# A change to a kernel

A Trainium2 kernel in raw Bass. Each change is traced through the code before it is run; then its result is given, and at the end why.

## The inputs

From the reference program:

~~~python
D_MODEL = 1024
BATCH = 1
SEQ = 512
DEPTH = 1
N_HEADS = 16
HEAD_DIM = 64
N_KV = 4
GROUP = N_HEADS // N_KV
ROPE_DIM = HEAD_DIM // 4
ROPE_THETA = 500000.0
CMP_BLOCK = 32
CMP_STRIDE = 16
CMP_HIDDEN = 4 * HEAD_DIM
SEL_BLOCK = 64
SEL_TOPK = 16
WINDOW = 512
Q_BLOCK = 128
CONV_DIM = D_MODEL
CONV_WIDTH = 31
D_FF = ((8 * D_MODEL // 3 + 255) // 256) * 256
EPS = 1e-6
SPLIT_SIZES = [N_HEADS * HEAD_DIM] + [N_KV * HEAD_DIM] * 6 + [3 * N_HEADS, CONV_DIM, CONV_DIM, D_MODEL, D_MODEL]
IN_COLS = sum(SPLIT_SIZES)
_first_inputs = first_inputs
_narrow_inputs = first_inputs
POOL_WINDOWS = (2, 4, 8, 16)
N_POOL_GROUPS = 4
POOL_WIDTH = D_MODEL // 2
POOL_GROUP = POOL_WIDTH // N_POOL_GROUPS
POOL_OUT_GROUP = D_MODEL // N_POOL_GROUPS
DN_HEADS = 8
DN_HEAD_DIM = 128
DN_WIDTH = DN_HEADS * DN_HEAD_DIM
CONV_K = 4
CHUNK = 64
D_FF_2 = 4 * D_MODEL
PLE_DIM = 256
LN_EPS = 1e-5
RMS_EPS = 1e-6
L2_EPS = 1e-6
DEEPNORM_ALPHA = (2.0 * DEPTH) ** 0.25
QKV_WIDTH = 3 * DN_WIDTH
def setup_inputs(seed=0):
    out = dict(first_inputs(seed))
    for name, value in second_inputs(seed + 1).items():
        if name != "x":
            out[name + "_2"] = value
    for name, value in third_inputs(seed + 2).items():
        if name != "x":
            out[name + "_3"] = value
    return out
def setup_inputs(seed=0):
    import zlib
    import numpy as np
    out = dict(_drawn_inputs(seed))
    spreads = {}
    factors = {'g_mix_3': 2.69, 'g_pe_3': 19.821, 'sinks_3': 4.763, 'rel_bias_3': 4.497}
    for name, (base, spread) in spreads.items():
        noise = np.random.default_rng([zlib.crc32(name.encode()), seed]).standard_normal(out[name].shape)
        drawn = base * np.exp(spread * noise) if base else spread * noise
        out[name] = __import__('jax').numpy.asarray(drawn.astype(out[name].dtype))
    for name, factor in factors.items():
        out[name] = (out[name] * factor).astype(out[name].dtype)
    return out
~~~

## The kernel

This version passes the check below. Parts that the changes do not touch are left out, as marked.

~~~python
import math
from contextlib import ExitStack
import numpy as np
import concourse.bass as bass
from concourse import mybir
F32 = mybir.dt.float32
F32R = mybir.dt.float32r
I32 = mybir.dt.int32
ALU = mybir.AluOpType
ACT = mybir.ActivationFunctionType
AX = mybir.AxisListType
P = 128
S = 512
D = 1024
KT = D // P
TT = S // P
NH, DH, NKV = 16, 64, 4
GROUP = NH // NKV
TAPS = 31
QK_ORDER = [12, 13, 14, 15, 8, 9, 10, 11, 0, 1, 2, 3, 4, 5, 6, 7]
ROPED = [n for n in QK_ORDER if n < 14]
NCMP = 31
# ... lines 23 to 41 left out
def places(*named):
    at, n = {}, 0
    for name, k in named:
        at[name] = n
        n += k
    return at, n
COLS = {
# ... lines 49 to 54 left out
CONSTS = {
    1: places(("ident", 128), ("ones", 128), ("swap", 128), ("causal", 128), ("cmp_mask", 4 * NCMP), ("cmp_valid", 4),
              ("freq", 1), ("rope_s", 1), ("half_pi", 1)),
    2: places(("ident", 128), ("ones", 128), ("levels", 7 * 128), ("sum", 128), ("half", 128), ("mask", 128),
              ("per_count", 16), ("eps", 1)),
    3: places(("ident", 128), ("ones", 128), ("strict", 128), ("mask_t", 128), ("minus_sum", 128), ("minus_ones", 128), ("turn", 128), ("eps", 1)),
# ... lines 61 to 64 left out
def constants():
    c = np.zeros((3, P, N_CONSTS), np.float32)
    def put(block, name, a):
        a = np.asarray(a, np.float32).reshape(P, -1)
        at = CONSTS[block][0][name]
        c[block - 1, :, at:at + a.shape[1]] = a
    p = np.arange(P)
    k, m = p[:, None], p[None, :]
    for b in (1, 2, 3):
        put(b, "ident", np.eye(P))
# ... lines 75 to 78 left out
    ends = np.arange(NCMP) * 16 + 31
# ... lines 80 to 100 left out
def build(nc, t, out, blocks=(1, 2, 3)):
    ctx = ExitStack()
    FIRST, COUNT, LAST, n_units = plan(blocks)
    with ctx:
# ... lines 105 to 108 left out
        psum = ctx.enter_context(nc.psum_tensor("bank", [P, 8 * 512], F32))
        bank = [psum[:, 512 * i:512 * i + 512] for i in range(8)]
# ... lines 111 to 118 left out
        NC2 = NCMP + 1
        MASKS = 3 * P + TT * NC2 + 2 * NKV * NC2
# ... lines 121 to 134 left out
        def const(block, name, n=1, i=0):
            at = CONSTS[block][0][name] + i
            return cst[:, at:at + n]
        def edge_col(name, k):
            return edge[:, bass.ds(COLS[2][0][name] + k, 1)]
        ident, ones = const(1, "ident", 128), const(1, "ones", 128)
        IDENT_R, CAUSAL_R, CAUSAL_2R = big_r[:, 0:P], big_r[:, P:2 * P], big_r[:, P:3 * P]
        CMP_MASK_R = big_r[:, 3 * P:3 * P + TT * NC2]
        KC_R = big_r[:, 3 * P + TT * NC2:MASKS].rearrange("p (x g n) -> p x g n", x=2, g=NKV)
# ... lines 144 to 155 left out
        at = [MASKS]
        def region(n):
            a = at[0]
            at[0] += n
            assert at[0] <= BIG, at[0]
            return big[:, a:a + n]
        ZW = S + TAPS - 1
        Z = region(KT * ZW).rearrange("p (c t) -> p c t", t=ZW)
        Z_OUT = Z[:, :, TAPS - 1:]
        QUERIES = big_r[:, at[0]:at[0] + 16 * S].rearrange("p (h t) -> p h t", t=S)
        QK = region(16 * S).rearrange("p (c t) -> p c t", t=S)
        V_TOK = region(5 * TT * P).rearrange("p (u t f) -> p u t f", u=5, t=TT)
        GA = X
        TURNED = QK[:, 0:8]
        Q_RAW, K_RAW = X[:, 3], X[:, 4:8]
        def query_parts(h):
            p, o = (h % 2) * DH, (1 - h % 2) * DH
            return QUERIES[p:p + DH, h], QUERIES[o:o + DH, h], (Q_RAW if h < 2 else QK[:, h // 2])[p:p + DH]
        def key_raw(g, branch):
            return by_tile(K_RAW[(g % 2) * DH:(g % 2) * DH + DH, 2 * branch + g // 2])
        SCR = region(4 * S)
        COS, SIN = SCR[:, 0:S], SCR[:, S:2 * S]
        CONV_GATE = QK[:, 8:16]
        SHIFTED_1 = QK[:, 0:8]
        PT = SCR.rearrange("p (b a t) -> p b a t", b=2, a=2)
        PC_ROWS = region(2 * TT * NC2).rearrange("p (h n) -> p h n", h=2)
        PC = PC_ROWS.rearrange("p h (q n) -> p h q n", q=TT)
        PCT = region(2 * P).rearrange("p (b n) -> p b n", b=2)
        VC_T = region(TT * NKV * DH).rearrange("p (q f) -> p q f", q=TT)
        ROWS_3 = region(2 * S).rearrange("p (j n) -> p j n", j=2)
        def probabilities(n, j):
            return tmp[:, 2 * (n % 3) + j] if n % 3 < 2 else ROWS_3[:, j]
        CW2K = region(2 * P).rearrange("p (c d) -> p c d", c=2)
        CW2V = region(2 * DH).rearrange("p (c d) -> p c d", c=2)
        CST = region(4)
        CMP_FACTOR = region(8).rearrange("p (b q) -> p b q", b=2)
        MX = region(4).rearrange("p (b k) -> p b k", b=2)
        SUMS = region(8).rearrange("p (b k) -> p b k", b=4)
        FACTOR = region(4).rearrange("p (b k) -> p b k", b=2)
        HID = stat.rearrange("p a t -> p (a t)")[:, 0:4 * 124].rearrange("p (m c n) -> p m c n", m=2, c=2)
        HID_T = stat[0:124, 1].rearrange("p (m n) -> p m n", m=2)
        BLOCKS = act_f[:, 2 * KT * S:2 * KT * S + 4 * 8 * 124].rearrange("p (m c g n) -> p m c g n", m=2, c=16, g=NKV)
        CW1K = act_f[:, 3 * KT * S:4 * KT * S].rearrange("p (c n) -> p c n", n=256)
        at[0] = 0
        PAD = 3
        QKV = region(24 * (S + PAD)).rearrange("p (c t) -> p c t", t=S + PAD)
        QKV_T = QKV[:, :, PAD:]
        OUT2 = QKV_T[:, 16:24]
        Z_GATE, GATE_B2 = QKV_T[:, 0:8], QKV_T[:, 8:16]
        HT = region(20 * TT * 8).rearrange("p (x q h) -> p x q h", x=20, q=TT)
        BETA, DEC, GC, GL, LNB, LRQ, LRK, LC, S1, S2, GH, BE, EGLC, EGLAST, SPS, SPA, SPU, SPL, SPW, EXA = (HT[:, i] for i in range(20))
        after_heads = at[0]
        U_POOL = region(4 * (S + 16)).rearrange("p (c t) -> p c t", t=S + 16)
        WIN = region(2 * (S + 16)).rearrange("p (c t) -> p c t", t=S + 16)
        BA = region(TT * 16).rearrange("p (q c) -> p q c", q=TT)
        at[0] = after_heads
        YA = region(KT * S).rearrange("p (c t) -> p c t", t=S)
        tile4 = lambda: region(S).rearrange("p (q n) -> p q n", q=TT)
        PROJ = YA
        P_RAW = big[:, at[0]:at[0] + 2 * S].rearrange("p (c t) -> p c t", t=S)
        EMB_2 = big_r[:, at[0]:at[0] + 4 * S].rearrange("p (x c t) -> p x c t", x=2, t=S)
        RING = big[:, at[0] + 4 * S:at[0] + 8 * S].rearrange("p (c t) -> p c t", t=S)
        assert at[0] + 8 * S <= BIG
# ... lines 219 to 227 left out
        RB, QG = spare[:, :, 0:3], spare[:, :, 3]
        ROWS = RB[:, 1]
        head_rows = nc.dram_tensor("head_rows", (8, 3, S), F32, kind="Internal").ap() if 2 in blocks else None
        at[0] = 2 * P
# ... lines 232 to 271 left out
        qk_done, neg_ready, exp_done, tr_done, pt_kept, pv_done, merged = (
            sem(n) for n in ("qk_done", "neg_ready", "exp_done", "tr_done", "pt_kept", "pv_done", "merged"))
# ... lines 274 to 277 left out
        c_scores, c_shifted, c_exp, c_scaled, c_kept = (sem(n) for n in ("c_scores", "c_shifted", "c_exp", "c_scaled", "c_kept"))
# ... lines 279 to 324 left out
        def _(sp):
# ... lines 326 to 334 left out
            sp.dma_start(CW2K, t["cw2k"]).then_inc(params_in, 16)
# ... lines 336 to 346 left out
        def _(pool):
            if 1 in blocks:
                pool.memset(Z[:, :, 0:TAPS - 1], 0.0).then_inc(pad_cleared, 1)
            def low_half(U, u):
                pool.wait_ge(w_hi_ready, U + 1)
                pool.tensor_tensor(w_lo[:, u], raw[:, u].rearrange("p (k n) -> p k n", k=KT),
                                   w_hi[:, u].bitcast(F32), ALU.subtract).then_inc(w_lo_ready, 1)
# ... lines 354 to 357 left out
            def taps_beside(U):
# ... lines 359 to 361 left out
                for k in (KT - 2, KT - 1):
                    product, acc = stat[:, 0], stat[:, 1]
                    for j in range(TAPS):
# ... lines 365 to 371 left out
                        else:
                            pool.tensor_scalar(product, src, w, Z[:, k, 0:1], ALU.mult, ALU.add).then_inc(pool_step, 1)
                            pool.wait_ge(pool_step, (TAPS - 1) * (k - KT + 2) + j)
                            to, done = (acc, conv_tap) if j < TAPS - 1 else (src, conv_done)
                            pool.tensor_tensor(to, acc, product, ALU.add).then_inc(done, 1)
# ... lines 377 to 394 left out
            def decay_arguments(h):
                rows = RB[:, h % 2].rearrange("p x (q n) -> p x q n", q=TT)
                d = rows[:, 2]
# ... lines 398 to 404 left out
                pool.tensor_tensor(d, d, GC[:, :, h:h + 1].to_broadcast([P, TT, P]), ALU.subtract).then_inc(rb_step, 1)
# ... lines 406 to 414 left out
            else:
# ... lines 416 to 452 left out
                for n, (rows, parity, tiles) in enumerate(((slice(DH, P), 0, slice(0, 4)), (slice(DH, P), 0, slice(5, 8, 2)),
# ... lines 454 to 457 left out
                    pool.memset(KEYS3[rows, parity, tiles], 0.0).then_inc(pads_zero, 1)
# ... lines 459 to 465 left out
        def _(a):
            c = Count()
            def link(ins):
                ins.then_inc(act_step, 1)
                a.wait_ge(act_step, c.add("step"))
# ... lines 471 to 481 left out
            def pass_hi(U, u):
                a.wait_ge(mm_done, min(U - 1, FIRST["compress"]))
                n = U - FIRST["compress"]
                a.copy(w_hi[:, u, 0, n:n + 1], ident[:, 0:1]).then_inc(w_hi_ready, 1)
# ... lines 486 to 491 left out
            def rstd(to=1, dst=None, copy=None):
                a.wait_ge(var_ready, c.add("var"))
                link(a.activation(stat[:, 0], stat[:, 0], ACT.Ln))
                if copy is not None:
                    a.activation(copy, stat[:, 0], ACT.Exp, scale=-0.5)
                a.activation(stat[:, to] if dst is None else dst, stat[:, 0], ACT.Exp, scale=-0.5).then_inc(rstd_ready, 1)
# ... lines 498 to 542 left out
            def stage_with_operand(name, block, gain, dst, to=1):
# ... lines 544 to 556 left out
                rstd(to)
# ... lines 558 to 576 left out
            def token_major(name, n, dst, func=lambda k: ACT.Copy, between=lambda k: None, copied=True, whole=False):
                base = c["tok"]
                for k in range(n + 1):
# ... lines 580 to 588 left out
                    if k >= 1:
                        a.wait_ge(tok_tr, base + k)
                        for to, which in dst(k - 1):
                            ins = a.copy(to, bank[6 + (k - 1) % 2].rearrange("p (q n) -> p q n", q=TT)[:, :, which])
# ... lines 593 to 618 left out
            def last_rstd():
                base = c["var"] + 1
                for half, to, total in zip(HALVES, rstd_bank, sum_bank):
# ... lines 622 to 624 left out
                    a.activation(to[:, half], stat[:, 0, half], ACT.Exp, scale=-0.5).then_inc(rstd_ready, 1)
                for half in HALVES:
                    a.activation(stat[:, 1, half], stat[:, 0, half], ACT.Exp, scale=-0.5).then_inc(last_scaled, 1)
# ... lines 628 to 667 left out
            def block_1():
# ... lines 669 to 766 left out
                a.copy(KC_R[:, 0, :, 0:NCMP], bank[6][:, 0:124].rearrange("p (g n) -> p g n", g=NKV)).then_inc(kc_hi_made, 1)
# ... lines 768 to 774 left out
                for q in range(TT):
                    ins = a.copy(VC_T[q * NC2:q * NC2 + NCMP, q], bank[7][0:NCMP, 0:NKV * DH])
# ... lines 777 to 779 left out
                def keep_gate(p, at):
                    a.wait_ge(mm_done, FA + p + 1)
                    a.copy(GA[:, p], at).then_inc(act_read, 1)
# ... lines 783 to 794 left out
                        a.activation(tmp[:, k % 2], Z_OUT[:, k], ACT.Silu, bias=col(1, "conv_nb", k),
                                     scale=col(1, "conv_ng", k)).then_inc(full_made, 1)
                def exps(n):
                    b, kw = n % 2, (head_and_tile(n)[1] + 1) * P
                    a.wait_ge(neg_ready, n + 1)
                    if n >= 3:
                        a.wait_ge(tr_done, n - 2)
                    for j in range(2):
                        a.activation(by_tile(probabilities(n, j)[:, 0:kw]), score_branches(n)[:, j], ACT.Exp, bias=MX[:, b, j:j + 1],
                                     accum_out=SUMS[:, n % 4, j:j + 1]).then_inc(exp_done, 1)
                def scale_rows(n):
                    kw = (head_and_tile(n)[1] + 1) * P
                    a.wait_ge(factor_ready, n + 1)
                    a.wait_ge(exp_done, 2 * n + 2)
                    for j in range(2):
                        rows = probabilities(n, j)[:, 0:kw]
                        a.activation(rows, rows, ACT.Copy, scale=FACTOR[:, n % 2, j:j + 1]).then_inc(p_scaled, 1)
                def keep_pt(n):
                    h, qt = head_and_tile(n)
                    a.wait_ge(tr_done, n + 1)
                    if n >= 2:
                        a.wait_ge(pv_done, n // 2)
                    kw = (qt + 1) * P
                    a.copy(PT[:, n % 2, 0, 0:kw], bank[0][:, 0:kw]).then_inc(pt_kept, 1)
                    if qt == 0:
                        a.copy(PCT[:, h % 2], bank[0][:, P:2 * P]).then_inc(c_kept, 1)
                def compressed_exp(h):
                    a.wait_ge(c_shifted, h + 1)
                    a.activation(PC[:, h % 2, :, 0:NCMP], PC[:, h % 2, :, 0:NCMP], ACT.Exp).then_inc(c_exp, 1)
                compressed_exp(0)
                compressed_exp(1)
                exps(0)
                N = NH * TT
# ... lines 828 to 841 stand in the diff
                        split_hi(FA + 3 + n // 8, (FA + 3 + n // 8) % 2)
                a.wait_ge(lo_made, 2 * KT)
                base = c["centered"]
                split_hi(FIRST["conv_merge_gate"] + 1, (FIRST["conv_merge_gate"] + 1) % 2)
                for k in range(8):
                    U = FIRST["conv_merge_gate"] + k
                    a.wait_ge(mm_done, U + 1)
                    if k < 7:
                        split_hi(U + 2, U % 2)
                    a.activation(CONV_GATE[:, k], bank[U % 2][:], ACT.Sigmoid).then_inc(act_read, 1)
                    if k < 2:
                        for j in range(4 * k, 4 * k + 4):
                            a.activation(GA[:, j], GA[:, j], ACT.Sigmoid).then_inc(gates_open, 1)
                    if 1 <= k <= 3:
                        for j in ((0, 1), (2, 3, 4), (5, 6, 7))[k - 1]:
                            a.wait_ge(centered, base + j + 1)
                            square(tmp[:, j % 2], Z_OUT[:, j])
                    if k == 4:
                        rstd()
                    if k == 5:
                        silus(0, 4, base)
                    if k == 7:
                        silus(4, 8, base)
                c.add("centered", 2 * KT)
                c.add("read", 8)
# ... lines 867 to 883 left out
            def put_aside(name, n, j, to):
                a.wait_ge(proj_done, 3 * n + j + 1) if j < 3 else a.wait_ge(mm_done, FIRST[name] + 1)
                a.copy(to, bank[2 + j][:]).then_inc(proj_kept, 1)
                c.add("proj_kept")
            def send_aside(src, to, read, sent):
# ... lines 889 to 891 left out
                a.dma_start(to, src).then_inc(set_aside, 16)
            def block_2():
# ... lines 894 to 925 left out
                def log_decay_inputs():
                    a.wait_ge(sp_in, 2)
                    link(a.activation(SPA, SPS, ACT.Abs))
                    link(a.activation(SPU, SPA, ACT.Exp, scale=-1.0))
                    link(a.activation(EXA[:, 0], col(2, "a_log", 0, 8), ACT.Exp))
# ... lines 931 to 940 left out
                def row_decay(h):
                    a.wait_ge(eg_sum, 2 * h + 2)
                    a.activation(EG, EG, ACT.Exp).then_inc(eg_done, 1)
                def decay(h):
                    a.wait_ge(rb_masked, h + 1)
                    to = RB[:, h % 2, 0:2].rearrange("p x t -> p (x t)")
                    a.activation(to, to, ACT.Exp).then_inc(dt_done, 1)
# ... lines 948 to 952 left out
                for k in range(24):
# ... lines 954 to 974 left out
                    if k == 22:
                        tables(LOG_EXP)
                        a.wait_ge(rows_made, 2)
                        a.activation(BE, BE, ACT.Exp)
                        a.activation(EGLAST, GL, ACT.Exp)
                        a.activation(EGLC, EGLC, ACT.Exp).then_inc(decays, 1)
# ... lines 981 to 990 left out
                def sigmoid_by_exp(i, k):
                    to = tmp[:, 1 - i]
                    a.wait_ge(pool_step, POOL_TAPS + 8 + i)
                    link(a.activation(to, QKV_T[:, k], ACT.Exp, scale=-1.0))
                    link(a.activation(to, to, ACT.Ln, bias=1.0))
                    a.activation(to, to, ACT.Exp, scale=-1.0).then_inc(sigmoids, 1)
# ... lines 997 to 1028 left out
                def o_root(g):
                    a.wait_ge(o_sum, g + 1)
                    link(a.activation(tmp[:, 1], bank[7][:], ACT.Ln, scale=1.0 / P, bias=const(2, "eps")))
                    a.activation(tmp[:, 1], tmp[:, 1], ACT.Exp, scale=-0.5).then_inc(o_rstd, 1)
# ... lines 1033 to 1126 left out
            def block_3():
# ... lines 1128 to 1169 left out
                def softplus_tail(m):
# ... lines 1171 to 1176 left out
                    link(a.activation(e, e, ACT.Exp, scale=-1.0))
                    a.activation(e, e, ACT.Ln, bias=1.0).then_inc(sp_ready, 1)
                def weights(m):
# ... lines 1180 to 1183 left out
                    a.activation(tmp[:, m % 4, 0:w], bank[2 + m % 3][:, 0:w], ACT.Exp).then_inc(a_ready, 1)
                def window_exps(w):
                    a.wait_ge(sw_neg, w + 1)
                    a.activation(SW[:, 3, w % 2], SW[:, 1, w % 2], ACT.Exp, bias=col(3, "sinks", w // 2))
                    for j in range(2):
                        s = SC[:, w % 2, j, P if w % 2 == j == 0 else 0:]
                        ins = a.activation(s, s, ACT.Exp, bias=SW[:, 1, w % 2, j:j + 1], accum_out=SW[:, 2, w % 2, j:j + 1])
# ... lines 1191 to 1240 left out
        def _(v):
            c = Count()
            def link(ins):
                ins.then_inc(dve_step, 1)
                v.wait_ge(dve_step, c.add("step"))
# ... lines 1246 to 1273 left out
            def split(n, make, dst):
                full, made = c["full"], c["made"]
                for k in range(n + 1):
# ... lines 1277 to 1280 left out
                    if k >= 1:
# ... lines 1282 to 1285 left out
                        v.tensor_tensor(LO[dst][:, j], tmp[:, j % 2], HI[dst][:, j].bitcast(F32), ALU.subtract)\
# ... lines 1287 to 1307 left out
            def norm_factor():
# ... lines 1309 to 1311 left out
                v.scalar_tensor_tensor(stat[:, 0], bank[7][:], 1.0 / D, stat[:, 0], ALU.mult, ALU.subtract).then_inc(var_ready, 1)
# ... lines 1313 to 1332 left out
            def rest(dst):
                return lambda j: v.tensor_tensor(LO[dst][:, j], X[:, j], HI[dst][:, j].bitcast(F32), ALU.subtract)
# ... lines 1335 to 1351 left out
            def residual_add_final(name):
                first, used, base = FIRST[name], c["dve_read"], KT * c["sq_sum"]
                z0 = tmp[:, 3]
                def shifted_gained(k):
                    v.scalar_tensor_tensor(SHIFTED_1[:, k], X[:, k], col(1, "g_final", k), bank[6][:], ALU.mult,
                                           ALU.subtract).then_inc(shifted, 1)
# ... lines 1358 to 1388 left out
            def rms_norm(gain, dst, block=1, squares=False):
# ... lines 1390 to 1394 left out
                split(KT, lambda k, to: v.scalar_tensor_tensor(
                    to, X[:, k], col(block, gain, k), stat[:, 1], ALU.mult, ALU.mult).then_inc(full_made, 1), dst)
# ... lines 1397 to 1422 left out
            def residual_add_operand(name, block, gain, dst):
                first, made = FIRST[name], c["made"]
                for k in range(KT + 1):
# ... lines 1426 to 1428 left out
                    if k >= 1:
                        j = k - 1
                        v.wait_ge(hi_made, made + j + 1)
                        v.scalar_tensor_tensor(LO[dst][:, j], X[:, j], col(block, gain, j), HI[dst][:, j].bitcast(F32),
                                               ALU.mult, ALU.subtract).then_inc(lo_made, 1)
# ... lines 1434 to 1436 left out
            def scaled_operands(name, dst):
                first, n = FIRST[name], COUNT[name] // 2
                reads, used, made = c["act_read"], c["dve_read"], c["made"]
                with v.Fori(0, n) as i:
# ... lines 1441 to 1453 left out
                    v.tensor_tensor(lo, tmp[:, 3], hi.bitcast(F32), ALU.subtract).then_inc(lo_made, 1)
# ... lines 1455 to 1458 left out
            def block_1():
                v.memset(PC, 0.0).then_inc(pads_zero, 1)
# ... lines 1461 to 1463 left out
                for k in range(KT):
                    v.wait_ge(hi_made, k + 1)
                    v.scalar_tensor_tensor(LO[B][:, k], X[:, k], col(1, "g_mix", k), HI[B][:, k].bitcast(F32),
                                           ALU.mult, ALU.subtract).then_inc(lo_made, 1)
# ... lines 1468 to 1473 left out
                def low(k):
                    v.wait_ge(hi_made, KT + k + 1)
                    v.tensor_tensor(LO[A][:, k], QK[:, k], HI[A][:, k].bitcast(F32), ALU.subtract).then_inc(lo_made, 1)
# ... lines 1477 to 1587 left out
                for i in range(8):
                    v.wait_ge(q_hi_made, i + 1)
                    for h in (14 - 2 * i, 15 - 2 * i):
                        hi, lo, raw_q = query_parts(h)
                        ins = v.tensor_tensor(lo, raw_q, hi.bitcast(F32), ALU.subtract)
# ... lines 1593 to 1596 left out
                for dst, name, width in ((IDENT_R, "ident", P), (CAUSAL_R, "causal", P), (CAUSAL_2R[:, P:], "causal", P),
                                         (CMP_MASK_R.rearrange("p (q n) -> p q n", q=TT)[:, :, 0:NCMP], "cmp_mask", TT * NCMP)):
# ... lines 1599 to 1601 left out
                v.tensor_tensor(KC_R[:, 1, :, 0:NCMP], bank[6][:, 0:124].rearrange("p (g n) -> p g n", g=NKV),
                                KC_R[:, 0, :, 0:NCMP].bitcast(F32), ALU.subtract).then_inc(cmp_ready, 1)
                def keys_low(g, j):
                    own = key_half(g, 0, j, g % 2).bitcast(F32)
                    v.wait_ge(k_hi_made, 4 * g + 2 * j + 2)
                    for half in range(2):
                        v.tensor_tensor(key_half(g, 1, j, half), key_raw(g, j), own, ALU.subtract).then_inc(k_lo_made, 1)
                for g in range(2):
                    for j in range(2):
                        keys_low(g, j)
                gates_before = c["act_read"] + 8 + 16 + 5
                reads = gates_before + 8
                def maxima(n):
                    b = n % 2
                    v.wait_ge(qk_done, n + 1)
                    v.tensor_reduce(MX[:, b], score_branches(n), AX.XY, ALU.max, negate=True).then_inc(neg_ready, 1)
                def row_factor(n):
                    h, qt = head_and_tile(n)
                    v.wait_ge(exp_done, 2 * n + 2)
                    link(v.reciprocal(FACTOR[:, n % 2], SUMS[:, n % 4, :]))
                    v.tensor_tensor(FACTOR[:, n % 2], FACTOR[:, n % 2], V_TOK[:, 4, qt, NH + h:h + 2 * NH + 1:NH],
                                    ALU.mult).then_inc(factor_ready, 1)
                def keep_second_pt(n):
                    kw = (head_and_tile(n)[1] + 1) * P
                    v.wait_ge(tr_done, n + 1)
                    if n >= 2:
                        v.wait_ge(pv_done, n // 2)
                    v.tensor_copy(PT[:, n % 2, 1, 0:kw], bank[6][:, 0:kw]).then_inc(pt_kept, 1)
                def per_row(x):
# ... lines 1631 to 1637 stand in the diff
                        v.wait_ge(tr_done, (h // 2 - 1) * 8 + h % 2 + 1)
                    v.tensor_tensor(PC[:, h % 2, :, 0:NCMP], sc, per_row(CST), ALU.subtract).then_inc(c_shifted, 1)
                def compressed_sum(h):
                    to, rows = CMP_FACTOR[:, h % 2], PC[:, h % 2, :, 0:NCMP]
                    v.wait_ge(c_exp, h + 1)
                    link(v.tensor_reduce(to, rows, AX.X, ALU.add))
                    link(v.reciprocal(to, to))
                    link(v.tensor_tensor(to, to, V_TOK[:, 4, :, h:h + 1].rearrange("p q a -> p (q a)"), ALU.mult))
                    v.tensor_tensor(rows, rows, per_row(to), ALU.mult).then_inc(c_scaled, 1)
                def keep_heads(hp):
                    v.wait_ge(pv_done, 4 * hp + 4)
                    v.tensor_copy(TURNED[:, hp], bank[7]).then_inc(o_read, 1)
                N = NH * TT
                v.wait_ge(pads_zero, 3)
# ... lines 1652 to 1657 stand in the diff
                compressed_sum(0)
                compressed_sum(1)
                for n in range(N + 3):
                    if 2 <= n < N + 2:
# ... lines 1662 to 1669 stand in the diff
                        if n % 8 in (4, 6):
                            compressed_sum(n // 8 * 2 + 2 + (n % 8 == 6))
                    if 4 <= n < 8:
                        keys_low(2 + (n - 4) // 2, n % 2)
                    if n >= 10 and (n - 10) % 8 == 0:
                        keep_heads((n - 10) // 8)
                v.wait_ge(o_read, 8)
                v.wait_ge(conv_done, KT)
                for k in range(KT):
                    add_chunk(Z_OUT, k)
                center(Z_OUT)
                variance()
                for k in range(KT):
                    v.tensor_tensor(Z_OUT[:, k], Z_OUT[:, k], stat[:, 1], ALU.mult).then_inc(centered, 1)
                split(KT, lambda k, to: None, B)
                v.wait_ge(act_read, reads + 8)
                v.wait_ge(gates_open, 8)
                first, made, used = FIRST["conv_out"], c["made"], c["dve_read"]
                with v.Fori(0, 4) as i:
                    for u in range(2):
                        n = 2 * i + u
                        z = Z[:, bass.ds(n, 1), TAPS - 1:].rearrange("p a t -> p (a t)")
                        hi = HI[A][:, bass.ds(n, 1), :].rearrange("p a t -> p (a t)")
                        lo = LO[A][:, bass.ds(n, 1), :].rearrange("p a t -> p (a t)")
                        g = GA[:, bass.ds(n, 1), :].rearrange("p a t -> p (a t)")
                        v.tensor_tensor(g, g, TURNED[:, bass.ds(n, 1), :].rearrange("p a t -> p (a t)"), ALU.mult).then_inc(attn_gated, 1)
                        v.wait_ge(mm_done, first + n + 1)
                        v.scalar_tensor_tensor(z, bank[(first + u) % 2][:], col(1, "b_conv_out", n),
# ... lines 1698 to 1705 left out
                        v.tensor_tensor(lo, z, hi.bitcast(F32), ALU.subtract).then_inc(lo_made, 1)
# ... lines 1707 to 1719 left out
            def to_operand(src, dst, k):
                v.tensor_copy(HI[dst][:, k], src).then_inc(hi_made, 1)
                v.wait_ge(hi_made, c.add("made"))
                v.tensor_tensor(LO[dst][:, k], src, HI[dst][:, k].bitcast(F32), ALU.subtract).then_inc(lo_made, 1)
            def squared_relu(name, dst, scaled=False):
# ... lines 1725 to 1727 left out
                with v.Fori(0, 4) as i:
                    for u in range(2):
# ... lines 1730 to 1748 left out
                        v.tensor_tensor(lo, y, hi.bitcast(F32), ALU.subtract).then_inc(lo_made, 1)
# ... lines 1750 to 1752 left out
            def put_aside(n, to):
                for j in range(2):
                    v.wait_ge(proj_done, 3 * n + j + 1)
                    v.tensor_copy(to[:, j], bank[2 + j][:]).then_inc(proj_read, 1)
            ALPHA = 2.0 ** 0.25
            def block_2():
# ... lines 1759 to 1769 left out
                for g in range(4):
# ... lines 1771 to 1780 left out
                    link(v.tensor_tensor(WIN[:, 0, 16:], src[:, 16:], U_POOL[:, g, 16:], ALU.subtract))
# ... lines 1782 to 1825 left out
                for i in range(12):
# ... lines 1827 to 1831 left out
                    if i == 9:
# ... lines 1833 to 1836 left out
                        v.tensor_tensor(EGLC, GL, GH, ALU.subtract).then_inc(dve_step, 1)
                        v.tensor_tensor(BE, GC, GH, ALU.add).then_inc(dve_step, 1)
                        v.wait_ge(dve_step, c.add("step", 5))
                        link(v.tensor_tensor(SPS, GC, LC, ALU.subtract))
                        v.tensor_tensor(EGLC, EGLC, GC, ALU.subtract).then_inc(dve_step, 1)
# ... lines 1842 to 1851 left out
                identities = ident.unsqueeze(1).to_broadcast([P, 2, P])
                def first_decay_arguments():
                    v.wait_ge(rows_in[0], 16)
                    v.tensor_tensor(EG, RB[:, 0, 1], RB[:, 0, 2], ALU.add).then_inc(eg_sum, 1)
                    for q in range(TT):
                        ins = v.scalar_tensor_tensor(XM[:, q], quads(RB[:, 0, 2])[:, q], SPS[:, q, 0:1], const(2, "mask", 128),
                                                     ALU.subtract, ALU.add)
# ... lines 1859 to 1869 left out
                def first_level(h, half):
# ... lines 1871 to 1877 left out
                    v.tensor_tensor(UM[h % 2][:, p], identities, XM[:, p], ALU.subtract).then_inc(u_ready, 1)
# ... lines 1879 to 1892 left out
                def wider(h, l):
                    for half in range(2):
                        p = slice(2 * half, 2 * half + 2)
                        v.wait_ge(y_done, 12 * h + 2 * (l - 1) + half + 1)
                        v.tensor_tensor(UM[h % 2][:, p], UM[h % 2][:, p], quads(bank[4 + half])[:, 0:2],
                                        ALU.subtract).then_inc(u_ready, 1)
# ... lines 1899 to 1957 left out
                with v.Fori(0, 4) as i:
                    for u in range(2):
# ... lines 1960 to 1975 left out
                        v.tensor_tensor(lo, both, hi.bitcast(F32), ALU.subtract).then_inc(lo_made, 1)
# ... lines 1977 to 2047 left out
            def block_3():
                next_block(3)
                v.memset(SC[:, 0, 0], NEG).then_inc(rel_fill, 1)
                norm_chunks(lambda j: v.scalar_tensor_tensor(LO[A][:, j], X[:, j], edge_col("g_mix_3", j), HI[A][:, j].bitcast(F32),
                                                             ALU.mult, ALU.subtract))
# ... lines 2053 to 2055 left out
                for k in range(12):
# ... lines 2057 to 2066 left out
                    if k == 4:
                        v.wait_ge(bias_sum, 1)
                        v.memset(SC[:, 0, 0, 0:P], NEG).then_inc(rel_fill, 1)
                        v.tensor_copy(IDENT_R, ident).then_inc(masks_made, 1)
# ... lines 2071 to 2150 left out
                for n in range(8):
# ... lines 2152 to 2162 left out
                    v.tensor_tensor(LO[A][:, n], tmp[:, n % 2], HI[A][:, n].bitcast(F32), ALU.subtract).then_inc(lo_made, 1)
# ... lines 2164 to 2185 left out
        def _(pe):
# ... lines 2187 to 2197 left out
            def unit(U, s, dst, nk=KT, made=None, before_last=None, to=None):
                pe.wait_ge(w_lo_ready, U + 1)
                for k in range(nk):
# ... lines 2201 to 2204 left out
                    ins = three(bank[s if to is None else to][:], w_hi[:, s, k], w_lo[:, s, k], HI[dst][:, k], LO[dst][:, k],
# ... lines 2206 to 2316 left out
            def token_major(name, n, between=lambda k: None, reader=act_read):
                tok, key = c["tok"], "act_read" if reader is act_read else "dve_read"
                banks_free(True)
                for k in range(n + 1):
# ... lines 2321 to 2328 left out
                    if k >= 1:
# ... lines 2330 to 2332 left out
                        for q in range(TT):
                            ins = pe.transpose(bank[6 + (k - 1) % 2][:, q * P:q * P + P], stat[:, (k - 1) % 2, q * P:q * P + P], ident)
# ... lines 2335 to 2338 left out
            def block_1():
# ... lines 2340 to 2361 left out
                def turn_hidden(m):
                    for mt in range(2):
                        ins = pe.transpose(bank[2 + m][:, mt * 124:(mt + 1) * 124], HID_T[:, m, mt * P:mt * P + P], ident[0:124, 0:124])
# ... lines 2365 to 2385 left out
                pe.wait_ge(hidden_ready, 1)
                turn_hidden(0)
                values_part(3)
                pe.wait_ge(hidden_ready, 2)
                for mt in range(2):
                    ins = pe.matmul(bank[6][:, 0:124], CW2K[:, mt], HID[:, 0, mt], start=mt == 0, stop=mt == 1)
                ins.then_inc(cmp_sum, 1)
                pe.wait_ge(hidden_ready, 3)
                turn_hidden(1)
                pe.wait_ge(hidden_ready, 4)
                for g in range(NKV):
                    for mt in range(2):
                        ins = pe.matmul(bank[7][0:NCMP, g * DH:(g + 1) * DH], HID[:, 1, mt, g * NCMP:(g + 1) * NCMP], CW2V[:, mt],
                                        start=mt == 0, stop=mt == 1)
                ins.then_inc(cmp_sum, 1)
                FA = FIRST["attn_gate"]
                banks_free()
                for p in range(2):
                    unit(FA + p, (FA + p) % 2, A)
                pe.wait_ge(cmp_ready, 2)
                def scores(n):
                    h, qt = head_and_tile(n)
                    g, q = h // GROUP, QUERIES[:, h, qt * P:qt * P + P]
                    n_cols = 2 * (qt + 1) * P
                    if n % (4 * GROUP) == 0:
# ... lines 2411 to 2417 stand in the diff
                        e = min(a + S, n_cols)
                        pe.matmul(o[:, a:e], q, KEYS[:, g, 0, a:e], start=True, stop=False)
                        pe.matmul(o[:, a:e], q, KEYS[:, g, 1, a:e], start=False, stop=e < n_cols)
                    pe.matmul(o[:, n_cols - 2 * P:], IDENT_R, CAUSAL_2R, start=False, stop=True).then_inc(qk_done, 1)
                def compressed_scores(h):
# ... lines 2423 to 2429 stand in the diff
                            ins = pe.matmul(bank[5][:, at + qt * NC2:at + (qt + 1) * NC2], QUERIES[:, h, qt * P:qt * P + P], KC_R[:, x, g],
                                            start=False, stop=qt == TT - 1 and x == 1, skip_group_check=True)
                    ins.then_inc(c_scores, 1)
                def gate_filler(i):
                    U, k = FA + 2 + i // KT, i % KT
                    if k == 0:
                        pe.wait_ge(w_lo_ready, U + 1)
                        pe.wait_ge(act_read, c["act_read"] + 2 + i // KT)
                    ins = three(bank[1], w_hi[:, U % 2, k], w_lo[:, U % 2, k], HI[A][:, k], LO[A][:, k], k == 0, k == KT - 1)
                    if k == KT - 1:
                        ins.then_inc(mm_done, 1)
                def transposes(n):
                    h, qt = head_and_tile(n)
                    pe.wait_ge(p_scaled, 2 * n + 2)
                    if n >= 1:
                        pe.wait_ge(pt_kept, 2 * n)
                    if n % 8 in (1, 2):
                        pe.wait_ge(c_kept, n // 8 * 2 + n % 8)
                    if qt == 0:
                        pe.wait_ge(c_scaled, h + 1)
                        pe.transpose(bank[0][:, P:2 * P], PC_ROWS[:, h % 2], ident)
                    for j in range(2):
                        for k in range(qt + 1):
                            ins = pe.transpose(bank[6 * j][:, k * P:k * P + P], probabilities(n, j)[:, k * P:k * P + P], ident)
                    ins.then_inc(tr_done, 1)
                def values(n):
                    h, qt = head_and_tile(n)
                    g = h // GROUP
                    pe.wait_ge(pt_kept, 2 * n + 4)
                    pe.wait_ge(c_kept, h + 2)
                    if qt == 0 and h:
                        pe.wait_ge(o_read, h // 2)
                    def both_heads(v_rows, p_cols, start, stop):
                        for x in range(2):
                            ins = pe.matmul(bank[7][x * DH:x * DH + DH, qt * P:qt * P + P], v_rows, p_cols(x), start=start, stop=stop,
                                            tile_position=(0, x * DH), skip_group_check=True)
                        return ins
                    for j in range(2):
                        for k in range(qt + 1):
                            both_heads(V_TOK[:, 2 * j + g // 2, k, (g % 2) * DH:(g % 2) * DH + DH],
                                       lambda x: PT[:, x, j, k * P:k * P + P], j == 0 and k == 0, False)
                    both_heads(VC_T[:, qt, g * DH:(g + 1) * DH], lambda x: PCT[:, x], False, True).then_inc(pv_done, 1)
                pe.wait_ge(act_read, c["act_read"] + 2)
                pe.wait_ge(tok_kept, 5)
                pe.wait_ge(masks_made, 4)
                pe.wait_ge(q_lo_made, 8)
                pe.wait_ge(conv_done, KT * 3 // 4)
                N = NH * TT
# ... lines 2478 to 2488 stand in the diff
                        values(n - 3)
                    if 1 <= n <= N:
                        transposes(n - 1)
                c.add("act_read", 8)
                for k in range(KT):
                    U = FIRST["conv_merge_gate"] + k
                    if k:
                        pe.wait_ge(act_read, c["act_read"] + k - 1)
                    unit(U, U % 2, A)
                    if k == 1:
                        pe.wait_ge(o_read, 8)
                        mean()
                    if k == 4:
                        sum_squares()
                c.add("act_read", KT)
                last["reader"] = "act_read"
                single("conv_out", dve_read, B, fresh=True)
                single("attn_out", dve_read, A, fresh=True)
                for q in range(3):
                    scaled_pairs(f"ffn_up_{q}", B, q == 0)
                    single(f"ffn_down_{q}", dve_read, A, COUNT[f"ffn_up_{q}"] // 2, fresh=True,
                           pivot=pivot(pivot_ready, 1, tmp[:, 3]) if q == 2 else None)
                    if q == 0:
                        c.add("made", 2)
            def next_block(b):
                if b == blocks[0]:
# ... lines 2515 to 2571 left out
            def block_2():
# ... lines 2573 to 2579 left out
                def length_squares(k):
                    pe.wait_ge(l2_sq, k + 1)
                    for q in range(TT):
                        at = k // 8 * 32 + q * 8 + k % 8
                        ins = pe.matmul(bank[5][:, at:at + 1], tmp[:, 2 + k % 2, q * P:q * P + P], ones[:, 0:1], start=True, stop=True)
# ... lines 2585 to 2593 left out
                for k in range(24):
# ... lines 2595 to 2602 left out
                    if k == 20:
                        pe.wait_ge(rows_made, 2)
                        for q in range(TT):
                            pe.transpose(bank[2][0:8, q * P:q * P + P], S1[:, q], ident)
                            pe.transpose(bank[3][0:8, q * P:q * P + P], S2[:, q], ident)
                            ins = pe.transpose(bank[4][0:8, q * P:q * P + P], GC[:, q], ident)
# ... lines 2609 to 2621 left out
                def tokens_and_scores(h):
# ... lines 2623 to 2626 left out
                    for p in range(TT):
                        ins = pe.transpose(bank[2][:, quad[p]], k[:, quad[p]], ident)
                    ins.then_inc(tok_done, 1)
                    for p in range(TT):
                        ins = pe.transpose(bank[3][:, quad[p]], val[:, quad[p]], ident)
# ... lines 2632 to 2660 left out
                def level_turn(h):
                    for half in range(2):
                        pe.wait_ge(u_ready, 14 * h + 11 + half)
                        for j in range(2):
                            ins = pe.transpose(bank[2 + half][:, quad[j]], UM[h % 2][:, 2 * half + j], ident)
# ... lines 2666 to 2754 left out
            def block_3():
# ... lines 2756 to 2760 left out
                unit(first + 2, first % 2, A, to=2 + first % 2, before_last=sum_squares)
                unit(first + 3, (first + 1) % 2, A, to=2 + (first + 1) % 2)
# ... lines 2763 to 2783 left out
                def scores(m):
                    h, st = m // 4, 3 - m % 4
                    o = bank[2 + m % 3][:, 0:S - P * st]
                    if m >= 3:
                        pe.wait_ge(a_ready, m - 2)
                    pe.matmul(o, sb_keys(h)[:, st * P:st * P + P], QA[:, h // 2, st * P:],
                              start=True, stop=False, skip_group_check=True)
                    pe.matmul(o[:, 0:P], IDENT_R, CAUSAL_R, start=False, stop=False, skip_group_check=True).then_inc(z_ready, 1)
# ... lines 2792 to 2819 left out
                def window_transposes(w):
                    pe.wait_ge(sw_scaled, w + 1)
                    pe.wait_ge(sw_pt, w)
                    for j in range(2):
                        for e in range(1 if w % 2 == j == 0 else 0, 2):
                            ins = pe.transpose(bank[7][:, j * 256 + e * P:j * 256 + e * P + P], SC[:, w % 2, j, e * P:e * P + P], ident)
# ... lines 2826 to 2851 left out
                for i in range(34):
                    if i < 32:
                        scores(i)
# ... lines 2855 to 2890 left out
def units(w):
    K, N = w.shape
    n = -(-N // P)
    u = np.zeros((n, P, KT, P), np.float32)
    w = np.pad(w, ((0, 0), (0, n * P - N)))
# ... lines 2896 to 2903 left out
def stream_1(z):
    w = z["w_in"]
    edges = np.cumsum([0] + [NH * DH] + [NKV * DH] * 6 + [3 * NH] + [D] * 4)
# ... lines 2907 to 2933 left out
def columns(z):
    c = np.zeros((3, P, N_COLS), np.float32)
    def put(block, name, a, i=0):
        at = COLS[block][0][name] + i
        c[block - 1, :, at:at + a.shape[1]] = a
# ... lines 2939 to 2992 left out
~~~

## The check

Each version is built for the chip and then run in the instruction-level simulator with its race detector on. The run must end, and the outputs must be finite and agree with the reference within bounds. A version can fail by a data race, a semaphore race, a deadlock, NaN or inf, wrong values, a read of memory that it has not written, or a refusal by the build. The simulator fills memory that was never written with NaN and refuses most reads of bytes that still belong to an earlier tile.

## Change 1, to the kernel above

~~~diff
--- before.py
+++ after.py
@@ -828,14 +828,14 @@
                 for n in range(N + 2):
                     if n >= 2:
                         keep_pt(n - 2)
+                    if n + 1 < N:
+                        exps(n + 1)
                     if n < N:
                         scale_rows(n)
                     if n % 8 == 7 and n // 8 < 6:
                         keep_gate(n // 8 + 2, bank[1])
                     if n % 8 in (3, 4) and n // 8 + 1 < NH // 2:
                         compressed_exp(n // 8 * 2 + n % 8 - 1)
-                    if n + 1 < N:
-                        exps(n + 1)
                     if 3 <= n < 7:
                         keys_high(2 + (n - 3) // 2, (n - 3) % 2)
                     if n % 8 == 2 and n // 8 < 6:
@@ -1631,7 +1631,7 @@
                     return x.unsqueeze(2).to_broadcast([P, TT, NCMP])
                 def compressed_shift(h):
                     v.wait_ge(c_scores, h + 1)
-                    at = h % 2 * TT * NC2
+                    at = 2 * P + h % 2 * TT * NC2
                     sc = bank[5][:, at:at + TT * NC2].rearrange("p (q n) -> p q n", q=TT)[:, :, 0:NCMP]
                     link(v.tensor_reduce(CST, sc, AX.X, ALU.max))
                     if h >= 2:
@@ -1652,6 +1652,7 @@
                 compressed_shift(0)
                 compressed_shift(1)
                 maxima(0)
+                maxima(1)
                 v.wait_ge(tok_kept, 5)
                 for q in range(TT):
                     link(v.tensor_scalar(V_TOK[:, 4, q, 0:NH], V_TOK[:, 4, q, 0:NH], const(1, "cmp_valid", 1, q), None, ALU.mult))
@@ -1662,8 +1663,8 @@
                         keep_second_pt(n - 2)
                     if n < N:
                         row_factor(n)
-                    if n + 1 < N:
-                        maxima(n + 1)
+                    if n + 2 < N:
+                        maxima(n + 2)
                     if n // 8 + 1 < NH // 2:
                         if n % 8 in (2, 3):
                             compressed_shift(n // 8 * 2 + n % 8)
@@ -2411,7 +2412,7 @@
                         pe.wait_ge(k_lo_made, 4 * g + 4)
                     if n >= 2:
                         pe.wait_ge(exp_done, 2 * n - 2)
-                    if n % 8 == 5 and h + 1 < NH:
+                    if n % 8 == 7 and h + 1 < NH:
                         pe.wait_ge(c_shifted, h + 3)
                     o = score_tile(n)
                     for a in range(0, n_cols, S):
@@ -2423,7 +2424,7 @@
                     g = h // GROUP
                     if h:
                         pe.wait_ge(c_shifted, h)
-                    at = h % 2 * TT * NC2
+                    at = 2 * P + h % 2 * TT * NC2
                     pe.matmul(bank[5][:, at:at + TT * NC2], IDENT_R, CMP_MASK_R, start=True, stop=False, skip_group_check=True)
                     for qt in range(TT):
                         for x in range(2):
@@ -2478,11 +2479,12 @@
                 compressed_scores(0)
                 compressed_scores(1)
                 scores(0)
+                scores(1)
                 for n in range(N + 2):
                     if n < 6 * KT:
                         gate_filler(n)
-                    if n + 1 < N:
-                        scores(n + 1)
+                    if n + 2 < N:
+                        scores(n + 2)
                     if n % 8 in (0, 2) and n // 8 + 1 < NH // 2:
                         compressed_scores(n // 8 * 2 + 2 + (n % 8 == 2))
                     if n % 2 and n >= 3:
~~~

### Trace

1. Hunks, in order.
   - ACT loop: `exps(n + 1)` moves ahead of `scale_rows(n)`, `keep_gate` and `compressed_exp`. It touches the probabilities ring, `MX`, `SUMS`, `exp_done`, `neg_ready`.
   - DVE `compressed_shift`: reads bank 5 from column 2 * P + h % 2 * 128 instead of h % 2 * 128.
   - DVE: `maxima(1)` is added up front, and `maxima(n + 2)` replaces `maxima(n + 1)`. It touches `MX`, `neg_ready`, `qk_done`.
   - PE `scores`: the `c_shifted` wait moves from n % 8 == 5 to n % 8 == 7.
   - PE `compressed_scores`: the output moves by 256 columns in bank 5.
   - PE loop: `scores(1)` is added up front, and `scores(n + 2)` replaces `scores(n + 1)`.

2. Geometry. NC2 = 32 and TT = 4, so each head takes 128 columns. The new ranges are 256:384 and 384:512, inside the 512-column bank, and writer and reader use the same formula. The bodies of `head_and_tile` and `score_tile` are left out. The printed uses give h = 2 * (n // 8) + n % 2 and qt = n % 8 // 2. Two score tiles of up to 1024 columns fit only banks 2 to 5, given that banks 0, 1, 6 and 7 are taken. The old wait at n % 8 == 5 (qt 2, 768 columns) against compressed columns 0:256 places odd tiles in banks 4 and 5. Tile 5 uses bank 5 columns 0:256. Tile 7 uses all of bank 5. Tiles 1 and 3 stay in bank 4.

3. Can two scores in flight overwrite an unread tile? `scores(n)` waits `exp_done` 2n - 2, which is both exps of n - 2. Scores(2) needs 2, scores(5) needs 8, scores(63) needs 124. Each exps follows its own maxima through `neg_ready`, so the tile of n - 2 is fully read. The line `pe.wait_ge(exp_done, 2 * n - 2)` closes it.

4. `MX` has two slots. Maxima(n + 2) overwrites the slot of n, but `row_factor(n)` just before waits `exp_done` 2n + 2. Maxima(2) therefore follows exps(0). The initial maxima(0) and maxima(1) use different slots.

5. Moved exps and the SBUF rings. Exps(n) waits `tr_done` n - 2, so transposes(n - 3) has released its probability slot. `SUMS` slot n % 4 was last read by row_factor(n - 4), and maxima(n) is issued after row_factor(n - 2). `FACTOR` slot n % 2 is read by scale_rows(n - 2). On DVE, `keep_second_pt(n - 2)` waits `tr_done` n - 1, and transposes(n - 2) waited `p_scaled` 2n - 2, so that slot is free before row_factor(n).

6. Is there a cycle?
   - Trip 0: PE issues scores(2) after exps(0), and DVE maxima(2) follows it. ACT exps(1) needs `neg_ready` 2, given by the prologue maxima(1).
   - Trip 2: PE issues scores(4), then compressed_scores(3), which needs `c_shifted` 3. DVE trip 2 runs maxima(4), whose scores come earlier on PE, then shift(2), whose `c_scores` 3 came in PE trip 0.
   - Trip 3: scores(5) needs exps(3), in ACT trip 2. DVE maxima(5) then shift(3) follow.
   - Trip 5: scores(7) needs `c_shifted` 4, from shift(3) in DVE trip 3.
   - Trip 11: values(8) needs `o_read` 1. DVE trip 10 gives it after `pv_done` 4, from values(6) in PE trip 9.
   - Last: scores(63) is issued in PE trip 61 and maxima(63) in DVE trip 61. For h = 15 the `c_shifted` wait is skipped because h + 1 < NH fails. No cycle appears.

7. Without its wait, does scores(5) write bank 5 while DVE reads it? Shift(2) is finished, since compressed_scores(3) waited `c_shifted` 3. Shift(3) stands behind maxima(5) on DVE, which waits `qk_done` 6, so it starts after the scores(5) write. The start of scores(5) clears written bits over bank 5. The Trainium skill's PSUM page says only the bits are cleared, not the data, so columns 384:512 keep head 3. Scores(7) overwrites them only after `c_shifted` 4.

8. Compressed scores against the previous group: compressed_scores(4) runs in PE trip 8. Scores(9) in trip 7 waited `exp_done` 16, so exps(7) has left bank 5. Tiles 9 and 11 do not reach bank 5 when compressed_scores(5) runs in trip 10.

9. Do ACT and DVE read bank 5 together? DVE trip 3 issues maxima(5), which increments `neg_ready` to 6, and then compressed_shift(3), which reads bank 5 columns 384:512 twice: a reduce and a subtract. ACT trip 4 now reaches exps(5) before compressed_exp(3). Exps(5) reads `score_branches(5)`, whose last key tile is columns 512:768 of the tile, that is bank 5 columns 0:256. Before, `compressed_exp(3)` stood ahead of exps(5) with `a.wait_ge(c_shifted, h + 1)`, and that ordered the pair. It now comes after.

10. Does another wait restore that order?
    - Exps(5) waits `neg_ready` 6, met before shift(3) starts, and `tr_done` 3.
    - Transposes(2), in PE trip 3, waits `p_scaled` 6, `pt_kept` 4 and `c_kept` 2. These rest on work before shift(3).
    - keep_pt(2) waits `pv_done` 1. Values(0) waits `pt_kept` 4 and `c_kept` 2.
    - compressed_exp(2) in ACT trip 3 waits only `c_shifted` 3.
    - scale_rows(3) waits `factor_ready` 4, given before maxima(5).
    
    Nothing waits for `c_shifted` 4. In the other direction, shift(3) waits `c_scores` 4 and `tr_done` 2, neither of which covers exps(5). The two accesses are unordered, and both are released by the end of maxima(5). The pattern repeats at n = 13, 21 and so on, up to 53.

11. Does a read pair count? The columns are disjoint and nothing is overwritten, so an address-only race check would let it through. The Trainium skill's PSUM page counts two engines on one bank and quadrant as a collision, reads against reads included, even on disjoint columns, and colliding reads return wrong data. All 128 partitions are used by both, so quadrants do not separate them.

12. Weighing. Slots, semaphore counts, shapes and the scores write all close. The one open place is bank 5, read by ACT in exps(5) and by DVE in compressed_shift(3), with the ordering `c_shifted` wait now behind the exps. The forecast is a PSUM bank conflict in the first attention group. The doubt is whether the check treats unordered reads as a conflict, and whether the unprinted `score_tile` matches step 2. If not, the version should pass.

Verdict before the run: it fails with a data race (chance of passing: 45 in 100).

### Result

The version failed with a data race.

~~~text
PsumBankConflict: PSUM bank conflict (core 0): Activation READ(bank) and the earlier DVE READ(bank) both use PSUM bank 5, partitions 0-31, and nothing orders them: the earlier instruction is DVE instruction #384 and engine Activation is only synchronized with DVE instructions through #382.
Prior Instruction I-5204 : DVE TensorTensor wait:S[tr_done]>=2 out=[dt.float32@big_set+18032:[[21592, 128], [32, 4], [1, 31]]] in=[dt.float32@bank_set+2944:[[4096, 128], [32, 4], [1, 31]], dt.float32@big_set+20848:[[21592, 128], [1, 4], [0, 31]]] op=AluOpType.subtract  update:S[c_shifted]++1
Current Instruction I-1060 : ACT Activation wait:S[tr_done]>=3 out=[dt.float32@big_set+19440:[[21592, 128], [1, 384]], dt.float32@big_set+20866:[[21592, 128], [1, 1]]] in=[dt.float32@bank_set+2048:[[4096, 128], [256, 3], [1, 128]], dt.float32@big_set+20862:[[21592, 128], [1, 1]], 1, 0] func=ActivationFunctionType.Exp  update:S[exp_done]++1
~~~

## Trying a fix

Steps 9 and 10 found it: DVE I-5204 is the subtract of compressed_shift(3) (tr_done 2), and Activation I-1060 is exps(5) (tr_done 3), both on bank 5. The moved exps call lost its order; exps(5) itself needs the c_shifted 4 wait, keeping the new issue order.

~~~diff
--- before.py
+++ after.py
@@ -796,6 +796,9 @@
                                      scale=col(1, "conv_ng", k)).then_inc(full_made, 1)
                 def exps(n):
-                    b, kw = n % 2, (head_and_tile(n)[1] + 1) * P
+                    b, (h, qt) = n % 2, head_and_tile(n)
+                    kw = (qt + 1) * P
                     a.wait_ge(neg_ready, n + 1)
+                    if n % 8 == 5 and h + 1 < NH:
+                        a.wait_ge(c_shifted, h + 3)
                     if n >= 3:
                         a.wait_ge(tr_done, n - 2)
~~~

For n = 5 the wait asks for c_shifted 4, at the end of compressed_shift(3), so the bank 5 reads are ordered; later groups follow alike and head 15 skips it. That shift needs c_scores 4 and tr_done 2, both reachable before exps(5), so no cycle appears. Tile 7 is already guarded by the wait in scores. The remaining risk is a hidden fault elsewhere in the deeper pipeline or in left-out lines. Chance of passing: 87 in 100.

The patched version passed the check.

The run confirms that the added `c_shifted` wait closes the conflict and that no second fault shows in the later groups; no chip run was made. The patch cures the fault: n % 8 == 5 covers each tile that can meet a pending shift, and tile 7 is held in `scores`. It gives up the overlap of `exps(5)`, and the ACT work queued behind it, with `compressed_shift(3)`. The change's hunks all stay.

## Why change 1 failed

The deciding rule is in the Trainium skill's PSUM page: two engines on one bank and quadrant collide, two reads included, even on disjoint columns. A chip would be harmed when the reads overlap: error 1004 and, for most such reads, wrong data.

Before the change several things protected the pair, among them: `maxima(5)` was issued one DVE trip after the shift, scores(5) was held for `c_shifted` 4, and `compressed_exp(3)` stood first on ACT.

The trace in hindsight. The forecast was right. Steps 9 and 10 decided it, and step 11 supplied the read-against-read rule.

Step 2 inferred `head_and_tile` and `score_tile` from printed uses; the offsets 2048 and 2944 confirm odd tiles from bank 4 and compressed columns from 384 of bank 5. The doubt in step 12, whether unordered reads count as a conflict, is settled by the message. The failing run did not reach the later trips of step 6; the patched version ran through them to the end, with no deadlock and no other conflict.

To carry over. When a change issues a PSUM access earlier or moves a wait that stood before it, list every access, read or write, that another engine makes to the same bank and quadrant, and find what still orders each pair; disjoint columns and read-only access do not excuse it.
